# A change to a kernel

A Trainium2 kernel in raw Bass. Each change is traced through the code before it is run; then its result is given, and at the end why.

## The inputs

From the reference program:

~~~python
D_MODEL = 1024
BATCH = 1
SEQ = 256
DEPTH = 2
DEC_BATCH = 1
DEC_SEQ = 256
PAST_LEN = 128
RET_HEADS = 4
RET_HEAD_DIM = 128
RET_WIDTH = RET_HEADS * RET_HEAD_DIM
DIFF_HEADS = 4
DIFF_HEAD_DIM = 64
DIFF_V_DIM = 2 * DIFF_HEAD_DIM
DIFF_WIDTH = DIFF_HEADS * DIFF_V_DIM
MIX_WIDTH = RET_WIDTH + DIFF_WIDTH
IN_COLS = 4 * RET_WIDTH + 3 * DIFF_WIDTH
D_FF = 2816
CHUNK = 128
Q_BLOCK = 128
REL_BUCKETS = 32
REL_MAX_DIST = 128
ROPE_BASE = 10000.0
EPS = 1e-6
kernel_name = "hybrid_retention_diffattn_macaron_encoder"
_drawn_inputs = setup_inputs
def setup_inputs(seed: int = 0) -> dict:
    key = jax.random.key(seed)
    ks = jax.random.split(key, 24)
    f32 = jnp.float32
    nrm = lambda k, s, sc: jax.random.normal(k, s, f32) * sc
    gain = lambda k, s: 1.0 + 0.02 * jax.random.normal(k, s, f32)
    gamma = 1.0 - 2.0 ** (-5.0 - np.arange(RET_HEADS, dtype=np.float32))
    base_logit = jnp.asarray(np.log(gamma / (1.0 - gamma)), f32)
    decay_logit = jnp.broadcast_to(base_logit, (DEPTH, 2, RET_HEADS)) + 0.01 * jax.random.normal(ks[8], (DEPTH, 2, RET_HEADS), f32)
    return {
        "x_prompt": jax.random.normal(ks[0], (BATCH, SEQ, D_MODEL), f32),
        "x_sample": jax.random.normal(ks[1], (DEC_BATCH, DEC_SEQ, D_MODEL), f32),
        "ffn1_norm": gain(ks[2], (DEPTH, D_MODEL)),
        "ffn1_wg": nrm(ks[3], (DEPTH, D_MODEL, D_FF), D_MODEL ** -0.5),
        "ffn1_wu": nrm(ks[4], (DEPTH, D_MODEL, D_FF), D_MODEL ** -0.5),
        "ffn1_wd": nrm(ks[5], (DEPTH, D_FF, D_MODEL), D_FF ** -0.5),
        "mix_norm": gain(ks[6], (DEPTH, D_MODEL)),
        "w_in": nrm(ks[7], (DEPTH, D_MODEL, IN_COLS), D_MODEL ** -0.5),
        "ret_decay_logit": decay_logit,
        "ret_gn_g": gain(ks[9], (DEPTH, RET_WIDTH)),
        "diff_qn_g": gain(ks[10], (DEPTH, 2, DIFF_HEAD_DIM)),
        "diff_kn_g": gain(ks[11], (DEPTH, 2, DIFF_HEAD_DIM)),
        "diff_lambda": nrm(ks[12], (DEPTH, 4, DIFF_HEAD_DIM), 0.1),
        "diff_subln_g": gain(ks[13], (DEPTH, DIFF_V_DIM)),
        "rel_bias_table": nrm(ks[14], (REL_BUCKETS, DIFF_HEADS), 0.1),
        "w_out": nrm(ks[15], (DEPTH, MIX_WIDTH, D_MODEL), MIX_WIDTH ** -0.5),
        "ffn2_norm": gain(ks[16], (DEPTH, D_MODEL)),
        "ffn2_wg": nrm(ks[17], (DEPTH, D_MODEL, D_FF), D_MODEL ** -0.5),
        "ffn2_wu": nrm(ks[18], (DEPTH, D_MODEL, D_FF), D_MODEL ** -0.5),
        "ffn2_wd": nrm(ks[19], (DEPTH, D_FF, D_MODEL), D_FF ** -0.5),
        "final_norm": gain(ks[20], (DEPTH, D_MODEL)),
    }
def setup_inputs(seed=0):
    import zlib
    import numpy as np
    out = dict(_drawn_inputs(seed))
    spreads = {}
    factors = {'ffn1_norm': 3.123,
     'ret_gn_g': 5.029,
     'diff_qn_g': 4.049,
     'diff_kn_g': 4.202,
     'diff_subln_g': 3.411,
     'ffn2_norm': 5.377}
    for name, (base, spread) in spreads.items():
        noise = np.random.default_rng([zlib.crc32(name.encode()), seed]).standard_normal(out[name].shape)
        drawn = base * np.exp(spread * noise) if base else spread * noise
        out[name] = __import__('jax').numpy.asarray(drawn.astype(out[name].dtype))
    for name, factor in factors.items():
        out[name] = (out[name] * factor).astype(out[name].dtype)
    return out
~~~

## The kernel

This version passes the check below. Parts that the changes do not touch are left out, as marked.

~~~python
import math
from contextlib import ExitStack
import numpy as np
import concourse.bass as bass
from concourse import mybir
F32 = mybir.dt.float32
F32R = mybir.dt.float32r
ALU = mybir.AluOpType
ACT = mybir.ActivationFunctionType
AX = mybir.AxisListType
P = 128
DEPTH = 2
SEQ = 256
BATCHES = 2
T = SEQ * BATCHES
D_MODEL = 1024
KD = D_MODEL // P
D_FF = 2816
NF = D_FF // P
CHUNKS = (8, 8, 6)
HEADS = 4
QT = SEQ // P
EPS = 1e-6
WIN = SEQ + P
# ... lines 25 to 27 left out
UT = 8
SLOTS = 4
# ... lines 30 to 32 left out
CLASSIC = 2
FAST = NF - CLASSIC
KH = KD // 2
PAIRED = 2
JS = UT // 2
E_DOWN = 2 * CLASSIC
E_ATT = E_DOWN + KD
E_OUT = E_ATT + PROJ_TILES
E_FFN2 = E_OUT + KD
# ... lines 42 to 47 stand in the diff
for _c in range(len(CHUNKS)):
    BLOCKS += [("t", _c, _i) for _i in range(0 if _c else CLASSIC, CHUNKS[_c])]
    if _c < PAIRED:
        BLOCKS += [("d", _c, _q) for _q in range(KD // 2)]
# ... lines 52 to 58 left out
def down_unit(f, k):
    return E_FFN[f] + E_DOWN + k
RAW_AT, TILES_OF = {}, []
# ... lines 62 to 118 left out
for _name, _n in (("mix_g", KD), ("ffn2_g", KD), ("final_g", KD), ("next_ffn1_g", KD), ("qn_g", 1), ("kn_g", 1),
                  ("subln_g", 1), ("gn_g", HEADS), ("decay", 2 * HEADS), ("lam_init", 1), ("lam_rest", 1)):
    PAR[_name] = slice(_at, _at + _n)
    _at += _n
N_PAR = _at
H_UPDATES = KD * (2 * len(CHUNKS) + 1)
STATS = 1 + 8 + HEADS + HEADS + 1 + 1
DVE_STEPS = 63
EARLY = 6
# ... lines 128 to 133 stand in the diff
    with ExitStack() as ctx:
        def sb(name, shape, dt=F32):
            return ctx.enter_context(nc.sbuf_tensor(name, shape, dt))
        def bank(name, shape):
# ... lines 138 to 143 left out
        a_hi = sb("a_hi", [P, UT, T], F32R)
        a_lo = sb("a_lo", [P, UT, T], F32R)
# ... lines 146 to 148 left out
        acc = sb("acc", [P, T])
        rms = sb("rms", [P, T])
        cs = sb("cs", [P, 2, T])
        bias = sb("bias", [P, HEADS, WIN])
# ... lines 153 to 157 left out
        ones = sb("ones", [P, P])
# ... lines 159 to 162 left out
        eps = sb("eps", [P, 1])
        fin_gain = sb("fin_gain", [P, KD])
# ... lines 165 to 169 left out
        with ExitStack() as ffn_only:
# ... lines 171 to 177 left out
            up = sb_ffn("up", [P, T])
# ... lines 179 to 202 left out
        pool_h = [a_t[:, :, :].rearrange("p a b -> p (a b)"), o_r[:, :]]
# ... lines 204 to 210 left out
        banks = [bank(f"bank{i}", [P, T]) for i in range(2)]
        pair = bank("pair", [P, 2, T])
        banks += [pair[:, 0, :], pair[:, 1, :]] + [bank(f"bank{i}", [P, T]) for i in range(4, 8)]
        banks = [b[:, :] if i not in (2, 3) else b for i, b in enumerate(banks)]
        gate_up = [(banks[0], banks[1]), (banks[2], banks[3])]
        down = [banks[2], banks[3]]
        odd_out, s14 = banks[2], banks[3]
        first_p6 = odd_out[:, 0:SEQ]
        prod = {1: banks[0][:, 0:SEQ], 2: banks[1][:, 0:SEQ], 6: banks[1][:, SEQ:T], 5: banks[4][:, 0:SEQ],
                7: banks[4][:, SEQ:T], 3: banks[5][:, 0:SEQ], 4: banks[5][:, SEQ:T]}
        proj = [banks[0], banks[1], banks[5]] + [banks[(t - 1) % 2] for t in range(3, PROJ_TILES)]
        out_banks = [banks[i] for i in (1, 0, 4, 5, 2, 3, 4, 5)]
        turned, o_diff, stat, o_ret = banks[4], banks[5], banks[6], banks[7]
# ... lines 224 to 229 stand in the diff
        row_dram = nc.dram_tensor("bias_rows", (HEADS, LINE), F32, kind="Internal").ap()
        line_dram = nc.dram_tensor("bias_lines", (HEADS, P, LINE), F32, kind="Internal").ap()
        per_layer = {}
        def signal(name, count):
            handle = sem(name)
            per_layer[id(handle)] = count
            return handle
        def at(signal_, l, n):
            count = per_layer[id(signal_)]
            return l * count + n if count else n
        raw_in = [signal(f"raw_in{s}", 16 * n) for s, n in enumerate(RAW_LOADS)]
        hi_done = signal("hi_done", UNITS)
        lo_done = signal("lo_done", UNITS)
# ... lines 243 to 249 left out
        sq_hi = signal("sq_hi", 4 * HEADS)
        sq_lo = signal("sq_lo", 4 * HEADS)
        lines_done = signal("lines_done", 0)
        lines_ready = signal("lines_ready", 0)
# ... lines 254 to 261 stand in the diff
        sq_done = signal("sq_done", 3 * KD)
        acc_done = signal("acc_done", 3 * KD)
        sq_next_done = signal("sq_next_done", KD)
        acc_next_done = signal("acc_next_done", KD)
# ... lines 266 to 272 left out
        stat_done = signal("stat_done", STATS)
        stat_free = signal("stat_free", STATS)
        rms_ready = signal("rms_ready", 4)
# ... lines 276 to 318 left out
        out_done = signal("out_done", KD * 3)
# ... lines 320 to 350 left out
        out_dma = signal("out_dma", 0)
# ... lines 352 to 359 left out
        def h_update(f, c, k):
            return (f * (len(CHUNKS) + 1) + c) * KD + k
        def down_output(f, k):
            return 2 * f * KD + k
# ... lines 364 to 367 left out
        def raw_block(b, which, half):
            at_ = (2 * which + half) * KH * P
            return raw_of(b)[:, at_:at_ + KH * P]
        def t4_slot(b):
            return FAST_SLOTS[b % 2][0 if first_pair(b) else 2]
# ... lines 373 to 379 stand in the diff
                if E_FFN[f] + E_DOWN <= e < E_FFN[f] + E_ATT:
                    return DOWN_SLOT[(e - E_FFN[f] - E_DOWN) % KD]
            return (e - E_ATT) % SLOTS
# ... lines 383 to 400 left out
        def stat_index(which, i=0):
            order = [("mix", 0)]
            for t in range(STEPS):
                if 1 <= t <= PROJ_TILES and TILES[t - 1][0] in ("dk", "dq"):
                    order.append(("qk", 2 * TILES[t - 1][1] + (TILES[t - 1][0] == "dq")))
                if (hd := at_step(subln_at, HEADS, t)) is not None:
                    order.append(("sub", hd))
                if (hd := at_step(ret_var_at, HEADS, t)) is not None:
                    order.append(("ret", hd))
            order += [("ffn2", 0), ("final", 0)]
            assert len(order) == STATS
            return order.index((which, i))
        block = ctx.enter_context(nc.Block())
        @block.sync
        def _(sp):
            def load(l, key, src, tiles):
                r = RAW_AT[key]
                before = RAW_BEFORE[min(l, 1), key]
                if before:
                    l_ = l + before[0] - min(l, 1)
                    if before[1][0] == "e":
                        sp.wait_ge(lo_done, at(lo_done, l_, before[1][1] + 1))
# ... lines 423 to 431 left out
            def opening():
                sp.dma_start(pr[:, PAR["next_ffn1_g"]], par[DEPTH - 1][:, PAR["next_ffn1_g"]])\
                    .then_inc(first_gain_in, 16)
                for e in range(2 * CLASSIC):
                    load(0, ("e", e), gate_source(0, 0, e // 2, e % 2), UT)
                    if e == 0:
                        for k in range(0, KD, 2):
                            sp.dma_start(h[:, k, :], x[:, k, :]).then_inc(x_in[k], 16)
            def load_ffn(l, f):
# ... lines 441 to 445 left out
                if f == 1:
                    sp.wait_ge(h_ready, at(h_ready, l, len(CHUNKS) * KD + KD))
                for b, (kind, c, n) in enumerate(BLOCKS):
# ... lines 449 to 454 left out
                    if f == 0 and b == CHUNKS[0] - CLASSIC - 1:
                        sp.wait_ge(up_ready, at(up_ready, l, 1))
                        sp.wait_ge(mix_lo_done, at(mix_lo_done, l, 8))
                        if l == 0:
                            sp.wait_ge(lines_done, at(lines_done, 0, 1))
                        sp.dma_start(pr[:, :], par[l]).then_inc(par_in, 16)
                        sp.dma_start(cs[:, :, :], cossin).then_inc(par_in, 16)
                        for half in range(2):
                            sp.dma_start(lam_rows[half], lam_vec[l][:, 0, half * P:(half + 1) * P]).then_inc(par_in, 16)
                        sp.dma_start(o_d[:, 0:WIN], rel[0]).then_inc(par_in, 16)
                        sp.dma_start(o_r[:, 0:WIN], rel[1]).then_inc(par_in, 16)
                        if l == 0:
                            for dst, src in ((ident[:, :], ident_in), (centre[:, :], centre_in)):
                                sp.dma_start(dst, src).then_inc(const_in, 16)
                n = CHUNKS[-1]
                for k in range(KD):
                    load(l, ("e", down_unit(f, k)), down_source(l, f, len(CHUNKS) - 1, k)[:, 0:n * P], n)
            for l in range(DEPTH):
                load_ffn(l, 0)
                for t in range(PROJ_TILES):
                    load(l, ("e", E_ATT + t), w_p[l * PROJ_TILES + t], UT)
# ... lines 476 to 488 stand in the diff
            pool.memset(blocks[:, :], 0.0).then_inc(consts, 1)
            pool.memset(eps[:, :], EPS).then_inc(consts, 1)
            pool.memset(rms[:, :], 1.0).then_inc(consts, 1)
# ... lines 492 to 495 left out
            pool.tensor_copy(ones_r[:, :], ones[:, :]).then_inc(consts_r, 1)
            pool.tensor_copy(blocks_r[:, :], blocks[:, :]).then_inc(consts_r, 1)
            def columns(ap):
# ... lines 499 to 505 stand in the diff
                    ins = pool.tensor_tensor(columns(lo_[:, part, :]), source[:, part.start * P:part.stop * P],
                                             columns(hi[:, part, :]).bitcast(F32), ALU.subtract)
                ins.then_inc(lo_done, 1)
            def lo_gate(l, f, b):
                m = index(f, b)
                pool.wait_ge(g_hi, at(g_hi, l, m + 1))
                hi, lo_ = w_tiles(FAST_SLOTS[b % 2][0])
                pool.tensor_tensor(columns(lo_), raw_tiles(RAW_AT["t", m, 0], UT), columns(hi).bitcast(F32),
# ... lines 514 to 523 left out
            def lo_differences(l, f, b):
                pool.wait_ge(t13_hi, at(t13_hi, l, index(f, b) + 1))
                hi, lo_ = w_tiles(FAST_SLOTS[b % 2][1])
# ... lines 527 to 530 left out
            def lo_b22(l, f, b):
                pool.wait_ge(b22_hi, at(b22_hi, l, index(f, b) + 1))
                hi, lo_ = w_tiles(FAST_SLOTS[b % 2][2], KH, KH)
# ... lines 534 to 565 left out
            def lo_square(l, which, i):
                squares, hi, lo_, n = split_square(which, i)
                pool.wait_ge(sq_hi, at(sq_hi, l, n + 1))
                pool.tensor_tensor(lo_, squares, hi.bitcast(F32), ALU.subtract).then_inc(sq_lo, 1)
            def attention(l):
                for t in range(AHEAD):
                    lo(l, E_ATT + t)
                for t in range(STEPS):
                    if t < PROJ_TILES:
# ... lines 575 to 577 left out
                        lo(l, E_ATT + AHEAD + t)
# ... lines 579 to 581 left out
                        lo_square(l, "ret", hd_n)
                for o in range(AHEAD, KD):
                    lo(l, E_OUT + o)
            for l in range(DEPTH):
# ... lines 586 to 595 stand in the diff
                hi, lo_ = w_tiles(w[0], 1, w[1])
                pe.matmul(out, hi[:, 0, :], m_hi, start=first, stop=False)
                pe.matmul(out, hi[:, 0, :], m_lo, start=False, stop=False)
                return pe.matmul(out, lo_[:, 0, :], m_hi, start=False, stop=last)
            def warm(count):
                for _i in range(count):
                    pe.matmul(stat[:, 0:P], ones[:, :], ones[:, :], start=True, stop=True)
# ... lines 603 to 605 left out
            def fresh_product(l, out, u, s, m_hi, m_lo):
# ... lines 607 to 610 left out
                pe.wait_ge(lo_done, at(lo_done, l, u + 1))
                for k in range(UT):
                    last = pe.matmul(out, w_lo[:, s, k, :], m_hi[:, k, :], start=False, stop=k == UT - 1)
                return last
            def first_two(l, outs, u, n0, done, between=None):
# ... lines 616 to 625 left out
                for s in range(2):
                    pe.wait_ge(lo_done, at(lo_done, l, u + s + 1))
# ... lines 628 to 634 left out
                for s in range(2):
                    for k in range(EARLY, KD):
                        if s == 0:
                            tile(k)
                        last = three(outs[s], (s, k), hg_hi[:, k, :], hg_lo[:, k, :], False, k == KD - 1)
# ... lines 640 to 642 left out
            def first_units():
# ... lines 644 to 678 left out
                for k in range(KD):
                    last = weight_low(1, k, k == KD - 1)
                last.then_inc(gu_done, 1)
            def product(out, s, m_hi, m_lo, tiles, before=None):
                for k in range(tiles):
                    if before:
                        before(k)
                    last = three(out, (s, k), m_hi[:, k, :], m_lo[:, k, :], k == 0, k == tiles - 1)
# ... lines 687 to 696 left out
            def split_statistic(l, weights, which, i):
                _, hi, lo, n = split_square(which, i)
# ... lines 699 to 727 left out
            def fast_product(q, w, half, m_hi, m_lo, ks=range(KH), out=None):
                for k in ks:
                    last = three(prod[q] if out is None else out, (w, KH * half + k), m_hi[:, k, :], m_lo[:, k, :], k == 0, k == KH - 1)
                if ks[-1] == KH - 1:
                    last.then_inc(p_done[q], 1)
            def blocks_of(rows, half):
                tokens = slice(rows * SEQ, (rows + 1) * SEQ)
                ks = slice(half * KH, (half + 1) * KH)
                return hg_hi[:, ks, tokens], hg_lo[:, ks, tokens]
            def gated_of(parity, rows):
                tokens = slice(rows * SEQ, (rows + 1) * SEQ)
                return [t[:, :, :].rearrange("p (j e) t -> p j e t", e=2)[:, :, parity, tokens] for t in (a_hi, a_lo)]
            def operand(kind, q):
# ... lines 741 to 744 left out
                if q in (3, 5):
                    tokens = slice(0, SEQ) if q == 5 else slice(SEQ, T)
# ... lines 747 to 822 left out
            def down_part(l, f, k, ks):
                c, n = len(CHUNKS) - 1, CHUNKS[-1]
                if ks[0] == 0:
                    pe.wait_ge(lo_done, at(lo_done, l, down_unit(f, k) + 1))
                    if k >= 2:
                        pe.wait_ge(h_ready, at(h_ready, l, h_update(f, c, k - 2) + 1))
                pe.wait_ge(a_ready, at(a_ready, l, tile_of(f, c, ks[-1]) + 1))
                for i in ks:
                    last = three(down[k % 2], (DOWN_SLOT[k], i), a_hi[:, i, :], a_lo[:, i, :], i == 0, i == n - 1)
                if ks[-1] == n - 1:
                    last.then_inc(out_done, 1)
            def ffn(l, f):
                classic_tiles(l, f)
                for b in range(NB):
                    if first_pair(b):
                        opening_pair(l, f, b)
                        continue
# ... lines 840 to 845 left out
                    p3(l, f, b)
                n = CHUNKS[-1]
                down_part(l, f, 0, range(0, n - 1))
# ... lines 849 to 856 stand in the diff
                for t in range(STEPS):
                    if t == 0:
                        first_two(l, proj, E_ATT, 1, proj_done)
                    elif t == 1:
                        norm_split_statistic(l, "mix", 0)
                    elif t < PROJ_TILES:
                        s = t % SLOTS
                        pe.wait_ge(lo_done, at(lo_done, l, E_ATT + t + 1))
                        if t >= 3:
                            pe.wait_ge(proj_free, at(proj_free, l, t - 2 if t < 5 else t - 1))
                        last = product(proj[t], s, hg_hi, hg_lo, KD)
                        last.then_inc(proj_done, 1)
# ... lines 869 to 873 left out
                    if (n := at_step(turn_at, N_ITEMS, t)) is not None:
# ... lines 875 to 877 left out
                        for kt in range(QT):
                            for j in range(QT):
                                q0 = (QT - 1 - j) * P
                                last = pe.transpose(turned[:, kt * SEQ + q0:kt * SEQ + q0 + P],
                                                    soft[n % SOFTS][:, 0, j, kt * P:(kt + 1) * P], ident[:, :])
                        last.then_inc(turn_done, 1)
                    if (n := at_step(mixv_at, N_ITEMS, t)) is not None:
# ... lines 885 to 888 left out
                        for kt in range(QT):
                            last = pe.matmul(o_diff[:, b * SEQ:(b + 1) * SEQ], v[:, b * QT + kt, hd_n, :],
                                             a_t[:, kt, :], start=kt == 0, stop=kt == QT - 1)
                        last.then_inc(mixv_done, 1)
                    if (n := at_step(scores_at, N_ITEMS, t)) is not None:
# ... lines 894 to 899 left out
                        for j in range(QT):
                            for half in range(2):
                                rows = slice(half * HALF, (half + 1) * HALF)
                                q0 = b * SEQ + (QT - 1 - j) * P
                                last = pe.matmul(pair[:, half, j * SEQ:(j + 1) * SEQ], q_[rows, q0:q0 + P],
                                                 k_[rows, b * SEQ:(b + 1) * SEQ], start=True, stop=True)
                        last.then_inc(pair_done, 1)
                    if kind in ("dv", "rv"):
# ... lines 908 to 913 left out
                        for tt in range(T // P):
                            value = values[:, tt * P:(tt + 1) * P]
                            last = pe.transpose(o_ret[:, tt * P:(tt + 1) * P], value, ident[:, :])
                        last.then_inc(value_done, 1)
                    if (hd_n := at_step(ret_scores_at, HEADS, t)) is not None:
# ... lines 919 to 921 left out
                        for b in range(2):
                            for j in range(QT):
                                k0 = b * SEQ + (QT - 1 - j) * P
                                last = pe.matmul(pair[:, b, j * SEQ:(j + 1) * SEQ], k_[:, k0:k0 + P],
# ... lines 926 to 931 left out
                    if (hd_n := at_step(ret_mixv_at, HEADS, t)) is not None:
                        pe.wait_ge(pair_free, at(pair_free, l, PAIRS.index(("r", hd_n)) + 1))
                        pe.wait_ge(centred, at(centred, l, hd_n + 1))
                        for b in range(2):
                            for j in range(QT):
                                last = pe.matmul(o_ret[:, b * SEQ:(b + 1) * SEQ], v[:, b * QT + QT - 1 - j, hd_n, :],
                                                 s4[:, b, j * SEQ:(j + 1) * SEQ], start=j == 0, stop=j == QT - 1)
                        last.then_inc(ret_mixv, 1)
# ... lines 940 to 942 left out
            def out_part(l, outs, ks):
                for o in outs:
                    if ks[0] == 0:
                        pe.wait_ge(lo_done, at(lo_done, l, E_OUT + o + 1))
# ... lines 947 to 952 left out
                    for k in ks:
                        if o == outs[0]:
                            pe.wait_ge(mix_ready, at(mix_ready, l, k + 1))
                        last = three(out_banks[o], (o, k), a_hi[:, k, :], a_lo[:, k, :], k == 0, k == KD - 1)
                    if ks[-1] == KD - 1:
                        last.then_inc(out_done, 1)
            def finish_out(l):
                out_part(l, range(4), range(7, 8))
                for o in range(4, KD):
                    if o >= 6:
                        pe.wait_ge(h_ready, at(h_ready, l, len(CHUNKS) * KD + o - 3))
                    last = fresh_product(l, out_banks[o], E_OUT + o, o % SLOTS, a_hi, a_lo)
                    last.then_inc(out_done, 1)
            pe.wait_ge(consts, at(consts, 0, 1))
            warm(WARM_UP)
            pe.wait_ge(consts, at(consts, 0, 6))
            for l in range(DEPTH):
                ffn(l, 0)
# ... lines 971 to 981 stand in the diff
                return ap.rearrange("p a b -> p (a b)")
            def raw_wait(l, key):
                act.wait_ge(raw_in[RAW_AT[key]], at(raw_in[RAW_AT[key]], l, 16 * (RAW_NTH[key] + 1)))
            def split(l, e):
                if e >= UNITS:
                    l, e = l + 1, e - UNITS
# ... lines 988 to 994 stand in the diff
                if b >= 2:
                    act.wait_ge(p_done[product], at(p_done[product], l, index(f, b) - 1))
                elif s in CLASSIC_SLOT:
# ... lines 998 to 1000 left out
            def hi_gate(l, f, b):
# ... lines 1002 to 1004 left out
                act.activation(columns(w_tiles(FAST_SLOTS[b % 2][0])[0]), raw_tiles(RAW_AT["t", m, 0], UT),
                               ACT.Copy).then_inc(g_hi, 1)
            def hi_differences(l, f, b):
# ... lines 1008 to 1010 left out
                hi = columns(w_tiles(FAST_SLOTS[b % 2][1])[0]).rearrange("p (a b) -> p a b", a=2)
                act.activation(hi, both, ACT.Copy).then_inc(t13_hi, 1)
            def hi_b22(l, f, b):
                raw_wait(l, ("t", index(f, b), 1))
                slot_free(l, f, b, 2, 3)
                hi, _ = w_tiles(FAST_SLOTS[b % 2][2], KH, KH)
                act.activation(columns(hi), raw_block(b, 1, 1), ACT.Copy).then_inc(b22_hi, 1)
# ... lines 1018 to 1025 left out
            def hi_t2(l, f, b):
                act.wait_ge(t2_done, at(t2_done, l, index(f, b) + 1))
                slot_free(l, f, b, 2, 6 if after_first_pair(b) else 4)
                act.activation(columns(w_tiles(FAST_SLOTS[b % 2][2], KH)[0]), t_sum, ACT.Copy).then_inc(x_hi, 1)
            def hi_t4(l, f, b):
# ... lines 1031 to 1034 left out
                act.activation(columns(w_tiles(t4_slot(b), KH)[0]), t_sum, ACT.Copy).then_inc(x_hi, 1)
# ... lines 1036 to 1056 left out
            def hi_gated(l, f, c, i):
# ... lines 1058 to 1063 left out
                act.activation(a_hi[:, i, :], gated, ACT.Copy).then_inc(a_hi_done, 1)
            def mix_terms(l, f, r):
                if r:
                    act.wait_ge(mix_lo_done, at(mix_lo_done, l, 8 * f + 2))
                elif f:
                    act.wait_ge(h_ready, at(h_ready, l, len(CHUNKS) * KD + KD))
                else:
                    act.wait_ge(acc_next_done, at(acc_next_done, l, KD if l else KD - 2))
                for k in range(KH):
                    act.activation(mix_sum[k // 2][:, (k % 2) * SEQ:(k % 2 + 1) * SEQ], h[:, KH * r + k, SEQ:T], ACT.Copy,
                                   scale=hg_gain(l, f, KH * r + k)).then_inc(mix_term, 1)
            def mix_high(l, f, r):
                for half in range(2):
                    act.wait_ge(mix_sum_done, at(mix_sum_done, l, 4 * KH * f + KH * r + 2 * half + 2))
                    if r == 3:
                        act.wait_ge(gu_done, at(gu_done, l, 2 * CLASSIC * (f + 1)))
                    act.activation(mixture(r)[0][:, 2 * half:2 * half + 2, :],
                                   mix_sum[half].rearrange("p (a b) -> p a b", a=2), ACT.Copy).then_inc(mix_hi_done, 1)
            def factor_log(l, index, out, scale):
                act.wait_ge(stat_done, at(stat_done, l, index + 1))
                act.activation(out, stat, ACT.Ln, bias=eps[:, 0:1], scale=scale).then_inc(stat_free, 1)
            def factor_exp(l, index, out, done):
                act.wait_ge(stat_free, at(stat_free, l, index + 1))
                act.activation(out, out, ACT.Exp, scale=-0.5).then_inc(done, 1)
# ... lines 1088 to 1100 stand in the diff
                squares, hi, _, n = split_square(which, i)
                act.wait_ge(done, at(done, l, i + 1))
                act.activation(hi, squares, ACT.Copy).then_inc(sq_hi, 1)
            def norm_high(l, n):
                if n < 3:
                    act.wait_ge(acc_done, at(acc_done, l, (n + 1) * KD))
# ... lines 1107 to 1110 left out
            def prepare(l, norm, k, gain, h_count):
                act.wait_ge(h_ready, at(h_ready, l, h_count + k + 1))
                act.activation(hg_hi[:, k, :], h[:, k, :], ACT.Copy, scale=par_at(gain, k)).then_inc(hg_hi_done, 1)
                square(l, norm, k)
# ... lines 1115 to 1122 stand in the diff
                if l == DEPTH - 1:
                    if k in POOL_SCALED:
                        act.activation(pool_h[k], h[:, k, :], ACT.Copy, scale=fin_gain[:, k:k + 1]).then_inc(gained, 1)
                    return
                act.activation(hg_hi[:, k, :], h[:, k, :], ACT.Copy, scale=next_gain[:, k:k + 1])\
                    .then_inc(hg_hi_done, 1)
                if k >= 2:
                    act.wait_ge(acc_next_done, at(acc_next_done, l, KD + k - 1))
                act.activation(next_sq[k % 2], h[:, k, :], ACT.Square, scale=par_at("final_g", k))\
                    .then_inc(sq_next_done, 1)
            def bias_step(step):
# ... lines 1134 to 1140 left out
                else:
# ... lines 1142 to 1144 left out
                    act.dma_start(bias[:, :, :], skew).then_inc(bias_in, 16)
            def opening_tiles(l, f):
# ... lines 1147 to 1153 left out
                if l and f == 0:
                    act.wait_ge(out_done, at(out_done, l - 1, down_output(1, 5) + 1))
# ... lines 1156 to 1217 left out
            def block_slot(l, f, b):
# ... lines 1219 to 1249 left out
                else:
# ... lines 1251 to 1255 left out
                    split(l, down_unit(f, 3))
            def ffn(l, f):
# ... lines 1258 to 1260 left out
                c, n = len(CHUNKS) - 1, CHUNKS[-1]
                silu(l, f, c, n - 1)
                hi_gated(l, f, c, n - 1)
                act.preload_act_table_set("natural_log_exp_and_others")
                act.wait_ge(p_done[7], at(p_done[7], l, index(f, NB)))
# ... lines 1266 to 1271 stand in the diff
                    if f == 0:
                        prepare(l, 0, k, "mix_g", h_update(f, c, 0))
                    else:
                        prepare_next(l, k, h_update(f, c, 0))
                    if k in (3, 4):
                        act.wait_ge(out_done, at(out_done, l, down_output(f, k) + 1))
                        split(l, down_unit(f, k + 3))
                    if k >= 5:
                        e = E_FFN[f] + E_ATT + k - 5
                        act.wait_ge(out_done, at(out_done, l, down_output(f, k - 5) + 1))
                        split(l, e)
                        if k == KD - 1 and f == 0:
                            act.wait_ge(out_done, at(out_done, l, down_output(f, 6) + 1))
                            split(l, e + 1)
            def layer_functions(l, part):
                if part == 0:
                    act.wait_ge(log_exp, at(log_exp, l, 1))
                    act.activation(lg[:, 2, :], lg[:, 1, :], ACT.Exp, scale=-1.0).then_inc(log_done, 1)
                    act.wait_ge(log_exp, at(log_exp, l, 2))
                    act.activation(lam[:, 0:2], lam[:, 0:2], ACT.Exp).then_inc(log_done, 1)
                elif part == 2:
                    for i in range(HEADS):
                        act.wait_ge(decay_arg, at(decay_arg, l, i + 1))
                        act.activation(decay[:, i, :], decay[:, i, :], ACT.Exp).then_inc(decay_exp, 1)
            def attention(l):
# ... lines 1297 to 1299 left out
                for t in range(STEPS):
# ... lines 1301 to 1358 left out
                    if (hd_n := at_step(ret_mixv_at, HEADS, t)) is not None:
                        act.wait_ge(ret_mixv, at(ret_mixv, l, hd_n + 1))
                        act.wait_ge(sq_lo, at(sq_lo, l, SQUARES.index(("ret", hd_n))))
                        act.activation(s3[:, 1, :], o_ret, ACT.Square).then_inc(ret_sq, 1)
# ... lines 1363 to 1375 left out
            for k in range(KD):
# ... lines 1377 to 1380 left out
                act.activation(first_sq[k % 4], h[:, k, :], ACT.Square).then_inc(sq_next_done, 1)
            act.wait_ge(consts, at(consts, 0, 6))
            for l in range(DEPTH):
                ffn(l, 0)
                attention(l)
                for k in range(KD):
                    if k >= 4:
                        prepare(l, 1, k, "ffn2_g", len(CHUNKS) * KD)
                    act.wait_ge(out_done, at(out_done, l, KD + k + 1))
                    split(l, E_OUT + AHEAD + k)
# ... lines 1391 to 1397 stand in the diff
            def norm(f):
                return rms[:, :] if f else acc[:, :]
            def next_step(l):
# ... lines 1401 to 1404 left out
            def lo_part(l, norm, k, gain):
                dve.wait_ge(hg_hi_done, at(hg_hi_done, l, norm * KD + k + 1))
# ... lines 1407 to 1409 left out
            def add_square(l, norm, k):
                dve.wait_ge(sq_done, at(sq_done, l, norm * KD + k + 1))
                if k == 0:
                    dve.tensor_copy(acc[:, :], norm_sq[0]).then_inc(acc_done, 1)
                else:
                    dve.wait_ge(acc_done, at(acc_done, l, norm * KD + k))
                    total = norm_total if k == KD - 1 else acc[:, :]
                    dve.tensor_tensor(total, norm_sq[k % 2], acc[:, :], ALU.add).then_inc(acc_done, 1)
# ... lines 1418 to 1430 left out
            def add_output(l, count, k, product, half):
                dve.wait_ge(out_done, at(out_done, l, count + 1))
                dve.scalar_tensor_tensor(out=h[:, k, :], in0=product, scalar=half, in1=h[:, k, :], op0=ALU.mult,
                                         op1=ALU.add).then_inc(h_ready, 1)
            def scale_h(l, k):
                dve.scalar_tensor_tensor(out=h[:, k, :], in0=h[:, k, :], scalar=fin_gain[:, k:k + 1], in1=rms[:, :],
                                         op0=ALU.mult, op1=ALU.mult).then_inc(scaled, 1)
# ... lines 1438 to 1449 left out
            def mix_low(l, f, r):
                for half in range(2):
                    dve.wait_ge(mix_hi_done, at(mix_hi_done, l, 8 * f + 2 * r + half + 1))
                    hi, lo_ = mixture(r)
# ... lines 1454 to 1481 left out
            def lo_t(l, f, b, which):
                dve.wait_ge(x_hi, at(x_hi, l, 2 * index(f, b) + which + 1))
                hi, lo_ = w_tiles(t4_slot(b) if which else FAST_SLOTS[b % 2][2], KH)
# ... lines 1485 to 1532 left out
            def fast_mult(l, f, b):
                m = index(f, b)
                _, c, i = BLOCKS[b]
# ... lines 1536 to 1568 left out
            def pair_outputs(l, f, b):
                m = index(f, b)
                _, c, q = BLOCKS[b]
# ... lines 1572 to 1684 left out
            def ffn(l, f):
                opening_tiles(l, f)
                for b in range(NB):
                    block_slot(l, f, b)
                c, n = len(CHUNKS) - 1, CHUNKS[-1]
                fast_gate(l, f, NB - 1)
                fast_mult(l, f, NB - 1)
# ... lines 1692 to 1709 stand in the diff
                if part == 0:
                    dve.wait_ge(par_in, at(par_in, l, 16 * 6))
                    dve.tensor_tensor(next_gain[:, :], pr[:, PAR["final_g"]], pr[:, PAR["next_ffn1_g"]], ALU.mult)\
                        .then_inc(dve_step, 1)
                    dve.wait_ge(dve_step, next_step(l))
                    if l:
                        dve.wait_ge(scaled, at(scaled, l - 1, KD))
                    dve.tensor_copy(fin_gain[:, :], pr[:, PAR["final_g"]]).then_inc(dve_step, 1)
# ... lines 1718 to 1733 left out
                elif part == 1:
                    dve.wait_ge(log_done, at(log_done, l, 1))
                    dve.tensor_scalar(s_, z, 2.0, None, ALU.add).then_inc(dve_step, 1)
# ... lines 1737 to 1859 left out
            def take_over(l, t):
# ... lines 1861 to 1863 left out
                if kind in ("rk", "rq"):
# ... lines 1865 to 1873 left out
                    dve.tensor_tensor(dst, dst, cross, ALU.add).then_inc(rot_ready, 1)
# ... lines 1875 to 1885 left out
                dve.tensor_tensor(dst, source, rms[:, :], ALU.mult).then_inc(proj_free, 1)
# ... lines 1887 to 1891 left out
            for l in range(DEPTH):
# ... lines 1893 to 1895 left out
                for k in range(KD):
                    add_output(l, KD + k, k, out_banks[k], 1.0)
                    lo_part(l, 2, k, par_at("ffn2_g", k))
# ... lines 1899 to 1909 stand in the diff
    nf = np.maximum(n, 1).astype(np.float32)
    large = max_exact + (np.log(nf / np.float32(max_exact)) / np.float32(math.log(max_dist / max_exact))
                         * np.float32(half - max_exact)).astype(np.int32)
    return (rel > 0) * half + np.where(n < max_exact, n, np.minimum(large, half - 1))
# ... lines 1914 to 1976 left out
~~~

## The check

Each version is built for the chip and then run in the instruction-level simulator with its race detector on. The run must end, and the outputs must be finite and agree with the reference within bounds. A version can fail by a data race, a semaphore race, a deadlock, NaN or inf, wrong values, a read of memory that it has not written, or a refusal by the build. The simulator fills memory that was never written with NaN and refuses most reads of bytes that still belong to an earlier tile. The race detector takes semaphore waits and drains, with what follows from them, as order. Queue order serves between TensorE's matmuls and transposes, except in the row-tile case below; on another engine it does not order a compute instruction's write after an earlier compute instruction's read, whatever the distance. It also counts as data races, when nothing orders them, two engines on one PSUM bank and 32-partition quadrant, reads included; two matmuls from different row tiles of one tiling mode into one bank and quadrant; and two Pool instructions in which different Q7 cores both read or both write the same 16 partitions, the cores being counted from each operand's start partition. A wait on an engine's compute instruction covers its earlier compute instructions. Most reads of SBUF or PSUM bytes last written under another tensor's name are refused, padding included.

## Change 1, to the kernel above

~~~diff
--- before.py
+++ after.py
@@ -42,6 +42,9 @@
 E_FFN = (0, E_FFN2)
 UNITS = E_FFN2 + E_ATT
 DOWN_SLOT = (0, 1, 2, 3, 4, 5, 3, 4)
+LAST_DOWN_SLOT = (0, 1, 2, 3, 4, 5, 0, 1)
+WHOLE = KD // 2
+HALVED = KD - WHOLE
 FAST_SLOTS = ((0, 1, 2), (3, 4, 5))
 CLASSIC_SLOT = (0, 1, 2, 5)
 BLOCKS = []
@@ -128,6 +131,7 @@
 WARM_UP = 16
 POOL_SCALED = (0, 1)
 OUT_ORDER = (2, 3, 0, 4, 5, 1, 6, 7)
+LATE_ON_ACT = (3, 4, 1, 7)
 DECAYS_SCALED_AT = HEADS
 BIAS_BLOCKS = [BLOCKS.index(_b) for _b in (("d", 0, 0), ("d", 0, 3), ("d", 1, 3))]
 def build(nc, x, w_gu, w_dn, w_p, w_o, par, lam_vec, table, one_hot, cossin, rel, ident_in, centre_in, y):
@@ -224,6 +228,8 @@
         gated, t_sum = banks[6], banks[7]
         norm_sq = [banks[6], banks[7]]
         next_sq = [banks[4], banks[5]]
+        half_stats = [banks[2], banks[3]]
+        half_banks = [banks[0], banks[1], banks[4], banks[5]]
         norm_total = norm_sq[(KD - 1) % 2]
         first_sq = [banks[4], banks[5], banks[7], banks[3]]
         mix_sum = [banks[4], banks[5]]
@@ -254,8 +260,16 @@
         par_in = signal("par_in", 16 * 6)
         h_ready = signal("h_ready", H_UPDATES)
         scaled = signal("scaled", KD)
+        half_out = signal("half_out", 0)
+        half_h = signal("half_h", 0)
+        half_sq = signal("half_sq", 0)
+        half_acc = signal("half_acc", 0)
+        half_stat = signal("half_stat", 0)
+        half_log = signal("half_log", 0)
+        half_factor = signal("half_factor", 0)
+        half_copied = signal("half_copied", 0)
+        half_scaled = signal("half_scaled", 0)
         gained = signal("gained", 0)
-        rms_copied = signal("rms_copied", 0)
         pool_scaled = signal("pool_scaled", 0)
         hg_hi_done = signal("hg_hi_done", 3 * KD)
         hg_ready = signal("hg_ready", 3 * KD)
@@ -373,7 +387,13 @@
         def w_tiles(s, n=UT, at_=0):
             hi, lo = (w_hi[:, s], w_lo[:, s]) if s < SLOTS else (w_hi_x[:, s - SLOTS], w_lo_x[:, s - SLOTS])
             return hi[:, at_:at_ + n, :], lo[:, at_:at_ + n, :]
-        def simple_slot(e):
+        def half_tokens(half):
+            return slice(half * SEQ, (half + 1) * SEQ)
+        def half_product(half, k):
+            return half_banks[k - WHOLE][:, half_tokens(half)]
+        def simple_slot(l, e):
+            if l == DEPTH - 1 and E_FFN[1] + E_DOWN <= e < E_FFN[1] + E_ATT:
+                return LAST_DOWN_SLOT[e - E_FFN[1] - E_DOWN]
             for f in range(2):
                 if E_FFN[f] <= e < E_FFN[f] + E_DOWN:
                     return CLASSIC_SLOT[e - E_FFN[f]]
@@ -476,13 +496,17 @@
                 for o in range(KD):
                     load(l, ("e", E_OUT + o), w_o[l * KD + o], UT)
                 load_ffn(l, 1)
-            for k in OUT_ORDER:
-                if k in POOL_SCALED:
-                    sp.wait_ge(pool_scaled, at(pool_scaled, 0, k + 1))
-                else:
-                    sp.wait_ge(scaled, at(scaled, DEPTH - 1, k + 1 - len(POOL_SCALED)))
-                sp.dma_start(y[:, k, :], h[:, k, :]).then_inc(out_dma, 16)
-            sp.wait_ge(out_dma, at(out_dma, 0, 16 * KD))
+            for half in range(2):
+                tokens = half_tokens(half)
+                for k in OUT_ORDER:
+                    if half and k in LATE_ON_ACT:
+                        continue
+                    if k in POOL_SCALED:
+                        sp.wait_ge(pool_scaled, at(pool_scaled, 0, len(POOL_SCALED) * half + k + 1))
+                    else:
+                        sp.wait_ge(half_scaled, at(half_scaled, 0, (KD - len(POOL_SCALED)) * half + k + 1 - len(POOL_SCALED)))
+                    sp.dma_start(y[:, k, tokens], h[:, k, tokens]).then_inc(out_dma, 16)
+            sp.wait_ge(out_dma, at(out_dma, 0, 16 * 2 * KD))
         @block.gpsimd
         def _(pool):
             pool.memset(ones[:, :], 1.0 / D_MODEL).then_inc(consts, 1)
@@ -499,7 +523,7 @@
                 return ap.rearrange("p a b -> p (a b)")
             def lo(l, e):
                 pool.wait_ge(hi_done, at(hi_done, l, e + 1))
-                hi, lo_ = w_tiles(simple_slot(e), TILES_OF[e])
+                hi, lo_ = w_tiles(simple_slot(l, e), TILES_OF[e])
                 source = raw_tiles(RAW_AT["e", e], TILES_OF[e])
                 half = TILES_OF[e] // 2
                 for part in (slice(0, half), slice(half, TILES_OF[e])):
@@ -586,10 +610,13 @@
                 ffn(l, 0)
                 attention(l)
                 ffn(l, 1)
-            for k in POOL_SCALED:
-                pool.wait_ge(gained, at(gained, 0, k + 1))
-                pool.wait_ge(rms_copied, at(rms_copied, 0, 1))
-                pool.tensor_tensor(h[:, k, :], pool_h[k], rms[:, :], ALU.mult).then_inc(pool_scaled, 1)
+            for half in range(2):
+                tokens = half_tokens(half)
+                for k in POOL_SCALED:
+                    pool.wait_ge(gained, at(gained, 0, k + 1))
+                    pool.wait_ge(half_copied, at(half_copied, 0, half + 1))
+                    pool.tensor_tensor(h[:, k, tokens], pool_h[k][:, tokens], rms[:, tokens], ALU.mult)\
+                        .then_inc(pool_scaled, 1)
         @block.tensor
         def _(pe):
             def three(out, w, m_hi, m_lo, first, last):
@@ -849,8 +876,25 @@
                 down_part(l, f, 1, range(0, n - 1))
                 down_part(l, f, 0, range(n - 1, n))
                 down_part(l, f, 1, range(n - 1, n))
-                for k in range(2, KD):
+                for k in range(2, WHOLE if l + f == DEPTH else KD):
                     down_part(l, f, k, range(0, n))
+            def half_down(half, k):
+                l, f, n = DEPTH - 1, 1, CHUNKS[-1]
+                tokens = half_tokens(half)
+                if half == 0:
+                    pe.wait_ge(lo_done, at(lo_done, l, down_unit(f, k) + 1))
+                else:
+                    pe.wait_ge(half_h, at(half_h, 0, k - WHOLE + 1))
+                for i in range(n):
+                    last = three(half_product(half, k), (LAST_DOWN_SLOT[k], i), a_hi[:, i, tokens], a_lo[:, i, tokens],
+                                 i == 0, i == n - 1)
+                last.then_inc(half_out, 1)
+            def half_statistic(half):
+                tokens = half_tokens(half)
+                pe.wait_ge(half_acc, at(half_acc, 0, (HALVED - 1) * (half + 1)))
+                pe.matmul(half_stats[half][:, tokens], ones[:, :], acc[:, tokens], start=True, stop=False)
+                pe.wait_ge(half_sq, at(half_sq, 0, HALVED * (half + 1)))
+                pe.matmul(half_stats[half][:, tokens], ones[:, :], up[:, tokens], start=False, stop=True)                    .then_inc(half_stat, 1)
             def attention(l):
                 pe.wait_ge(const_in, at(const_in, 0, 16 * 2))
                 pe.wait_ge(consts_r, at(consts_r, 0, 2))
@@ -971,11 +1015,13 @@
                 attention(l)
                 finish_out(l)
                 ffn(l, 1)
-            pe.wait_ge(acc_done, at(acc_done, l, 3 * KD - 1))
-            pe.wait_ge(stat_free, at(stat_free, l, stat_index("final")))
-            pe.matmul(stat, ones[:, :], acc[:, :], start=True, stop=False)
-            pe.wait_ge(sq_done, at(sq_done, l, 3 * KD))
-            pe.matmul(stat, ones[:, :], up[:, :], start=False, stop=True).then_inc(stat_done, 1)
+            for k in range(WHOLE, KD):
+                half_down(0, k)
+            half_down(1, WHOLE)
+            half_statistic(0)
+            for k in range(WHOLE + 1, KD):
+                half_down(1, k)
+            half_statistic(1)
         @block.scalar
         def _(act):
             def columns(ap):
@@ -988,7 +1034,7 @@
                 if l == DEPTH:
                     return
                 raw_wait(l, ("e", e))
-                hi, _ = w_tiles(simple_slot(e), TILES_OF[e])
+                hi, _ = w_tiles(simple_slot(l, e), TILES_OF[e])
                 act.activation(columns(hi), raw_tiles(RAW_AT["e", e], TILES_OF[e]), ACT.Copy).then_inc(hi_done, 1)
             def slot_free(l, f, b, part, product):
                 s = FAST_SLOTS[b % 2][part]
@@ -1088,13 +1134,45 @@
             def factor(l, index, out, scale, done):
                 factor_log(l, index, out, scale)
                 factor_exp(l, index, out, done)
-            def last_factor():
-                l, index = DEPTH - 1, stat_index("final")
-                act.wait_ge(stat_done, at(stat_done, l, index + 1))
-                act.activation(rms[:, :], stat, ACT.Ln, bias=eps[:, 0:1]).then_inc(stat_free, 1)
-                act.wait_ge(stat_free, at(stat_free, l, index + 1))
-                act.activation(stat, rms[:, :], ACT.Exp, scale=-0.5).then_inc(rms_ready, 1)
-                act.activation(rms[:, :], rms[:, :], ACT.Exp, scale=-0.5).then_inc(rms_copied, 1)
+            def half_last_factor(half):
+                tokens = half_tokens(half)
+                act.wait_ge(half_stat, at(half_stat, 0, half + 1))
+                act.activation(rms[:, tokens], half_stats[half][:, tokens], ACT.Ln, bias=eps[:, 0:1]).then_inc(half_log, 1)
+                act.wait_ge(half_log, at(half_log, 0, half + 1))
+                act.activation(half_stats[half][:, tokens], rms[:, tokens], ACT.Exp, scale=-0.5).then_inc(half_factor, 1)
+                act.activation(rms[:, tokens], rms[:, tokens], ACT.Exp, scale=-0.5).then_inc(half_copied, 1)
+            def half_square(half, k):
+                tokens = half_tokens(half)
+                act.wait_ge(half_h, at(half_h, 0, HALVED * half + k - WHOLE + 1))
+                if half == 0 and k < WHOLE + 2:
+                    act.wait_ge(acc_done, at(acc_done, DEPTH - 1, 2 * KD + k - 1))
+                elif half and k < WHOLE + 2:
+                    act.wait_ge(half_acc, at(half_acc, 0, HALVED - 1))
+                elif k < KD - 1:
+                    act.wait_ge(half_acc, at(half_acc, 0, (HALVED - 1) * half + k - WHOLE - 1))
+                out = up if k == KD - 1 else norm_sq[k % 2]
+                act.activation(out[:, tokens], h[:, k, tokens], ACT.Square).then_inc(half_sq, 1)
+            def last_outputs(l, f):
+                c = len(CHUNKS) - 1
+                for k in range(WHOLE):
+                    prepare_next(l, k, h_update(f, c, 0))
+                    if k in (1, 2):
+                        act.wait_ge(out_done, at(out_done, l, down_output(f, k - 1) + 1))
+                        split(l, down_unit(f, k + 5))
+                for k in range(WHOLE, KD):
+                    half_square(0, k)
+                half_square(1, WHOLE)
+                half_last_factor(0)
+                for k in range(WHOLE + 1, KD):
+                    half_square(1, k)
+                half_last_factor(1)
+                tokens = half_tokens(1)
+                for k in LATE_ON_ACT:
+                    if k in POOL_SCALED:
+                        act.wait_ge(pool_scaled, at(pool_scaled, 0, len(POOL_SCALED) + k + 1))
+                    else:
+                        act.wait_ge(half_scaled, at(half_scaled, 0, KD - len(POOL_SCALED) + k + 1 - len(POOL_SCALED)))
+                    act.dma_start(y[:, k, tokens], h[:, k, tokens]).then_inc(out_dma, 16)
             def par_at(name, k):
                 return pr[:, PAR[name].start + k:PAR[name].start + k + 1]
             def hi_square(l, which, i, done):
@@ -1115,8 +1193,7 @@
             def square(l, norm, k):
                 if k >= 2:
                     act.wait_ge(acc_done, at(acc_done, l, norm * KD + k - 1))
-                out = up[:, :] if (l, norm, k) == (DEPTH - 1, 2, KD - 1) else norm_sq[k % 2]
-                act.activation(out, h[:, k, :], ACT.Square).then_inc(sq_done, 1)
+                act.activation(norm_sq[k % 2], h[:, k, :], ACT.Square).then_inc(sq_done, 1)
             def prepare_next(l, k, h_count):
                 act.wait_ge(h_ready, at(h_ready, l, h_count + k + 1))
                 square(l, 2, k)
@@ -1266,6 +1343,9 @@
                 split(l, down_unit(f, 4))
                 act.wait_ge(p_done[3], at(p_done[3], l, index(f, NB)))
                 split(l, down_unit(f, 5))
+                if l + f == DEPTH:
+                    last_outputs(l, f)
+                    return
                 if f == 0:
                     act.wait_ge(par_in, at(par_in, l, 16 * 6))
                 for k in range(KD):
@@ -1391,7 +1471,6 @@
                     if k < 4:
                         prepare(l, 1, k, "ffn2_g", len(CHUNKS) * KD)
                 ffn(l, 1)
-            last_factor()
         @block.vector
         def _(dve):
             steps = [0]
@@ -1692,18 +1771,56 @@
                 lo_gated(l, f, c, n - 1)
                 if f == 0:
                     dve.wait_ge(par_in, at(par_in, l, 16 * 6))
-                for k in range(KD):
+                for k in range(WHOLE if l + f == DEPTH else KD):
                     add_output(l, down_output(f, k), k, down[k % 2], 0.5)
                     if f == 0:
                         lo_part(l, 1, k, par_at("mix_g", k))
                         add_square(l, 0, k)
                     else:
-                        if l < DEPTH - 1 or k < KD - 1:
-                            add_square(l, 2, k)
+                        add_square(l, 2, k)
                         if l == DEPTH - 1:
                             continue
                         lo_part(l, 3, k, next_gain[:, k:k + 1])
                         add_next_square(l, KD, k, next_sq)
+            def half_add(half, k):
+                tokens = half_tokens(half)
+                dve.wait_ge(half_out, at(half_out, 0, HALVED * half + k - WHOLE + 1))
+                dve.scalar_tensor_tensor(out=h[:, k, tokens], in0=half_product(half, k), scalar=0.5, in1=h[:, k, tokens],
+                                         op0=ALU.mult, op1=ALU.add).then_inc(half_h, 1)
+            def half_add_square(half, k):
+                tokens = half_tokens(half)
+                dve.wait_ge(half_sq, at(half_sq, 0, HALVED * half + k - WHOLE + 1))
+                if k == WHOLE:
+                    dve.wait_ge(acc_done, at(acc_done, DEPTH - 1, 2 * KD + WHOLE))
+                else:
+                    dve.wait_ge(half_acc, at(half_acc, 0, (HALVED - 1) * half + k - WHOLE))
+                dve.tensor_tensor(acc[:, tokens], norm_sq[k % 2][:, tokens], acc[:, tokens], ALU.add).then_inc(half_acc, 1)
+            def half_scale(half, k):
+                tokens = half_tokens(half)
+                if k == len(POOL_SCALED):
+                    dve.wait_ge(half_factor, at(half_factor, 0, half + 1))
+                dve.scalar_tensor_tensor(out=h[:, k, tokens], in0=h[:, k, tokens], scalar=fin_gain[:, k:k + 1],
+                                         in1=half_stats[half][:, tokens], op0=ALU.mult, op1=ALU.mult).then_inc(half_scaled, 1)
+            def last_halves():
+                for k in range(WHOLE, KD):
+                    half_add(0, k)
+                    if k < KD - 1:
+                        half_add_square(0, k)
+                half_add(1, 4)
+                half_add_square(1, 4)
+                half_add(1, 5)
+                half_scale(0, 2)
+                half_add_square(1, 5)
+                half_scale(0, 3)
+                half_scale(0, 4)
+                half_add(1, 6)
+                half_scale(0, 5)
+                half_add_square(1, 6)
+                half_scale(0, 6)
+                half_add(1, 7)
+                half_scale(0, 7)
+                for k in range(len(POOL_SCALED), KD):
+                    half_scale(1, k)
             def layer_functions(l, part, heads=()):
                 logit = pr[:, PAR["decay"]]
                 neg, mag, z, s_, p_, q_, t_, log_gamma = (lg[:, i, :] for i in range(8))
@@ -1899,11 +2016,7 @@
                     add_square(l, 1, k)
                 ffn(l, 1)
                 assert steps[0] == DVE_STEPS, steps[0]
-            dve.wait_ge(rms_ready, at(rms_ready, DEPTH - 1, 4))
-            for k in range(KD):
-                if k not in POOL_SCALED:
-                    dve.scalar_tensor_tensor(out=h[:, k, :], in0=h[:, k, :], scalar=fin_gain[:, k:k + 1], in1=stat,
-                                             op0=ALU.mult, op1=ALU.mult).then_inc(scaled, 1)
+            last_halves()
 def bucket_of(rel):
     half, max_exact, max_dist = 16, 8, 128
     n = np.abs(rel)
~~~

### Trace

1. Hunks in order.
- Constants: `LAST_DOWN_SLOT`, `WHOLE` = 4, `HALVED` = 4, `LATE_ON_ACT`.
- PSUM aliases: `half_stats` = banks 2, 3; `half_banks` = banks 0, 1, 4, 5.
- Nine `half_*` semaphores added, `rms_copied` removed.
- `simple_slot(l, e)`: new slots for the last layer's f = 1 down units, used in Pool `lo` and ScalarE `split`.
- SP: `y` stores by token half, final wait 16·2·KD.
- Pool: scaling of k = 0, 1 by half.
- TensorE: last `ffn` stops at k = 3; `half_down` and `half_statistic` replace the final statistic.
- ScalarE: `half_last_factor`, `half_square`, `last_outputs`; `square` always writes `norm_sq`; `last_factor` removed.
- VectorE: last loop stops at k = 3; `half_add`, `half_add_square`, `half_scale`, `last_halves`.

2. Weight slots. `down_part` still reads `DOWN_SLOT[k]` for k = 0..3, which equals `LAST_DOWN_SLOT` there. Units 6, 7 now go to slots 0, 1. `last_outputs` splits unit 6 at k = 1 after `out_done` ≥ `down_output(1, 0) + 1` = 17 and unit 7 at k = 2 after 18. Those counts mark the end of down parts 0 and 1, the last readers of slots 0 and 1. Pool's `lo` follows through `hi_done`. The reuse is ordered.

3. Counts of `out_dma`. SP issues 8 + 4 stores and ScalarE 4: 16 × 16 = 256 = `16 * 2 * KD`. Only the full count is waited on. `half_scaled` runs 1..6 for k = 2..7 of half 0 and 7..12 for half 1; SP waits 6·half + k − 1, ScalarE 6 + k − 1. `pool_scaled` waits 2·half + k + 1, and ScalarE's k = 1 waits 4. All match.

4. Deadlock? TensorE order: down(0,4..7), down(1,4), stat(0), down(1,5..7), stat(1). `half_statistic(0)` needs `half_acc` 3 and `half_sq` 4, both produced from half 0 only. VectorE's `half_add(1, 5)` needs `half_out` 6, which follows stat(0) and needs only `half_h` 2. `half_scale(0, 2)` needs `half_factor` 1. ScalarE reaches that after `half_square(1, 4)`, which needs `half_h` 5 and `half_acc` 3, both earlier on VectorE. `half_square(1, 5)` needs `half_h` 6, issued before the scale. `half_square(1, 6)` waits `half_acc` 3 + 6 − 4 − 1 = 4, given by `half_add_square(1, 4)`. stat(1) needs `half_acc` 6 and `half_sq` 8, both reachable. No cycle.

5. Banks 0, 1, 4, 5, TensorE against VectorE. Both halves of a k share one bank, and the Trainium skill, page "PSUM — Partial Sum Buffer", states that two engines collide on a bank and quadrant even at disjoint columns. `half_down(1, k)` waits `half_h` ≥ k − 3, the completion of `half_add(0, k)`, so the second write follows the read. `half_add(1, k)` waits `half_out` 4 + k − 3. For half 0 the only wait is `lo_done`. Pool's `lo` of unit 4 follows ScalarE's split, which follows `hi_gated(l, f, c, n - 1)`, and TensorE earlier waited on `a_ready` for the last tile in `down_part`. That `a_ready` comes presumably from VectorE's `lo_gated`, behind `fast_gate` and `fast_mult`, which follow the reads of `prod`. Those bodies are left out, so this is not settled from print. `start=True` on half 1 clears bits only after half 0's group has ended.

6. Banks 2, 3 as statistics. The last reads as `down` are `add_output` k = 2, 3. `half_acc` 3 is a later VectorE instruction, and a wait covers earlier ones, so stat(0)'s write to bank 2 is ordered. ScalarE reads and rewrites bank 2 behind `half_stat` and `half_log`; VectorE reads behind `half_factor`. Bank 3 is separate. Banks 2 and 3 are the two rows of `pair`, each 512 fp32, a bank apiece.

7. Banks 6, 7 (`norm_sq`), ScalarE writes against VectorE reads.
- sq(0,4), bank 6: waits `acc_done` 16 + 3 = 19, `add_square` k = 2, the last reader of bank 6. sq(0,5), bank 7: 20, k = 3. With k = 3 ≠ KD − 1 the total goes to `acc`.
- sq(0,6), bank 6: `half_acc` 1, the read of (0,4). sq(0,7) goes to `up`.
- sq(1,4), bank 6: `half_acc` 3, the read of (0,6). sq(1,5), bank 7: 3 covers (0,5).
- sq(1,6), bank 6: 4, the read of (1,4).
Each read waits `half_sq` of its own square. The next write to a bank always follows the last read of it.

8. `acc` and `up`. `half_add_square(1, 4)` waits `acc_done` 20 and touches columns 256..511, disjoint from those stat(0) reads in SBUF. (1,5) waits `half_acc` 4, (1,6) waits 5: the read-after-write chain holds. (0,5) waits 1, (0,6) waits 2. The write of `up` follows `half_h`, a VectorE instruction later than `fast_mult`; the old code used `up` for k = 7 the same way, and the halves are disjoint. The sum is squares 0..3 plus 4..6 in `acc`, plus 7 in `up`, against `ones` = 1/1024: all eight.

9. `h` in `half_scale`: is the write ordered after ScalarE's reads? `half_factor` half + 1 is a ScalarE instruction later than `square` k = 0..3 and `half_square(half, 4..7)`, so it covers them. The wait stands once, at k = 2, which is the first scale of each half. It also orders VectorE's own earlier writes: `half_add(0, 7)` → `half_h` 4 → sq(0,7) → factor. `half_scale(1, 7)` likewise follows sq(1,7). Interleaved `half_add(1, ·)` touches the other columns.

10. Pool. `h[:, k, tokens]` is written after `gained` k + 1, which follows both ScalarE reads of `h[:, k]`. `rms` is read behind `half_copied`. `pool_h[0]` flattens `a_t`; the old code used it against the 512 columns of `rms`, so slices 0:256 and 256:512 are in bounds. Two neighbouring Pool instructions read `rms` with all operands starting at partition 0, so each core keeps its own 16 partitions.

11. `rms` on ScalarE. The Ln write drops the old `stat_free` chain; earlier users of `rms` are VectorE's f = 1 reads, covered through `half_stat` ← `half_acc`. The in-place Exp writes `rms[:, tokens]` directly after the Exp that reads it into `half_stats`, with no wait between: a write after a read on one engine. The removed `last_factor` had the identical pair, `act.activation(stat, rms...)` then `act.activation(rms, rms...)`, and that version passes the same detector, so the pair is evidently accepted; the printed rule alone does not explain why, and the change leaves the pattern as it was.

12. Removed increments. In the last layer `scaled`, `rms_ready` 4, the final `stat_done`, `out_done` 21..24 and `h_ready` for k ≥ 4 no longer arrive. The printed waits on them were removed or apply to `l - 1`. `stat` (bank 6) no longer receives the final matmul. Operands are legal: one PSUM input per VectorE instruction, fp32 writes, DMA from ScalarE without cast.

13. Weighing. No printed line gives a certain fault: counts agree, no cycle forms, each shared bank has its wait. The riskiest new access is `half_down(1, k)` writing the bank that `half_add(0, k)` reads, closed by `pe.wait_ge(half_h, at(half_h, 0, k - WHOLE + 1))`. The open points are the half 0 writes to banks 0, 1, 4, 5 (step 5) and the pair in step 11, either of which would show as a data race. The forecast is a pass.

Verdict before the run: it passes the check (chance of passing: 77 in 100).

### Result

The version passed the check. It also gave the right result on a Trainium2 chip.

## Why change 1 passed

A near version failed with a data race:

~~~text
PsumBankConflict: PSUM bank conflict (core 0): DVE READ(bank0) and the earlier PE WRITE(bank0) both use PSUM bank 0, partitions 0-31, and nothing orders them: the earlier instruction is PE instruction #12446 and engine DVE is only synchronized with PE instructions through #12428.
Prior Instruction I-17117 :  PE Matmult out=[dt.float32@bank0_set+256:[[512, 128], [1, 256]]] in=[dt.float32r@a_hi_set+2560:[[4096, 128], [1, 256]], dt.float32r@w_lo_x_set+1664:[[2048, 128], [1, 128]]] start_tensor_calc=False stop_tensor_calc=True tile_size=(128, 128) tile_position=(0, 0)  update:S[half_out]++1
[cut]
~~~

From that version to this one (the hunks that bear on the fault; 5 others are left out):

~~~diff
--- before.py
+++ after.py
@@ -229,5 +229,6 @@
         norm_sq = [banks[6], banks[7]]
         next_sq = [banks[4], banks[5]]
-        half_banks = [[banks[0], banks[1]], [banks[4], banks[5]]]
+        half_stats = [banks[2], banks[3]]
+        half_banks = [banks[0], banks[1], banks[4], banks[5]]
         norm_total = norm_sq[(KD - 1) % 2]
         first_sq = [banks[4], banks[5], banks[7], banks[3]]
@@ -390,6 +391,5 @@
             return slice(half * SEQ, (half + 1) * SEQ)
         def half_product(half, k):
-            at_ = k - WHOLE
-            return half_banks[half][at_ // 2][:, (at_ % 2) * SEQ:(at_ % 2 + 1) * SEQ]
+            return half_banks[k - WHOLE][:, half_tokens(half)]
         def simple_slot(l, e):
             if l == DEPTH - 1 and E_FFN[1] + E_DOWN <= e < E_FFN[1] + E_ATT:
@@ -884,4 +884,6 @@
                 if half == 0:
                     pe.wait_ge(lo_done, at(lo_done, l, down_unit(f, k) + 1))
+                else:
+                    pe.wait_ge(half_h, at(half_h, 0, k - WHOLE + 1))
                 for i in range(n):
                     last = three(half_product(half, k), (LAST_DOWN_SLOT[k], i), a_hi[:, i, tokens], a_lo[:, i, tokens],
~~~

The exposed place is the PSUM bank of each half product. The deciding rule is in the Trainium skill, "PSUM — Partial Sum Buffer": two engines on one bank and quadrant collide even at disjoint columns. The message applies the same rule.

The near version's `half_banks[half][at_ // 2][:, (at_ % 2) * SEQ:...]` put k = 4 and k = 5 of half 0 in bank 0, columns 0:256 and 256:512. The message's matmul is the last of `half_down(0, 5)`: output `bank0_set+256`, `a_hi_set+2560` = 5 × 512 (i = 5, half 0), `w_lo_x_set+1664` = 1024 + 5 × 128 (slot 5), with `half_out`++. VectorE was synchronised only through #12428, and 12446 − 12428 = 18 = 6 tiles × 3 matmuls, one product earlier. The reader is likely `half_add(0, 4)`, which waits for `half_out` 1 only.

Here `half_banks[k - WHOLE][:, half_tokens(half)]` gives k = 4..7 banks 0, 1, 4, 5, so consecutive products of one half never share a bank. The sharing moves to the two halves of one k. There `pe.wait_ge(half_h, at(half_h, 0, k - WHOLE + 1))` holds half 1's write until `half_add(0, k)` has completed, and `half_add(1, k)` waits for `half_out` k + 1. This version without that `half_h` wait: not run.

The trace in hindsight. Step 5 decided it: it applied the bank rule at disjoint columns and closed the shared bank with the `half_h` wait. It did not state that k and k + 1 of one half lie in different banks, the property the near version lacked.

Step 5's ordering of the half 0 writes rested on left-out lines and a guess ("presumably from VectorE's `lo_gated`"). Steps 8, 10 and 11 leaned partly on the old code; step 11's unwaited pair of Exp instructions on `rms` rested on it alone. The pass shows that the detector accepts both open points; it does not explain why that pair is accepted.

To carry over. When a change packs 256-column matmul outputs two to a PSUM bank, list the bank of every product and check that TensorE's next write to a bank waits for the other engine's read of the earlier product there, or that this read waits for that write; disjoint columns do not separate them.
